# A change to a kernel

A Trainium2 kernel in raw Bass. Each change is traced through the code before it is run; then its result is given, and at the end why.

## The inputs

From the reference program:

~~~python
D_MODEL = 1024
BATCH = 1
SEQ = 1024
DEPTH = 1
HEAD_DIM = 64
N_Q_HEADS = 8
N_KV_HEADS = 2
Q_PER_KV = N_Q_HEADS // N_KV_HEADS
ATTN_WIDTH = N_Q_HEADS * HEAD_DIM
KV_WIDTH = N_KV_HEADS * HEAD_DIM
WINDOW = 128
BLOCK = 128
N_BUCKETS = 32
MAX_DISTANCE = 128
CONV_WIDTH = D_MODEL - ATTN_WIDTH
CONV_GROUPS = 8
CONV_K = 3
IN_PROJ_WIDTH = ATTN_WIDTH + 2 * KV_WIDTH + 3 * CONV_WIDTH
D_FF = -(-8 * D_MODEL // (3 * 256)) * 256
N_MOD = 6
EPS = 1e-6
NEG_INF = -1e30
kernel_name = "hymba_swa_sink_shortconv_adaln_block"
_drawn_inputs = setup_inputs
def setup_inputs(seed: int = 0) -> dict:
    key = jax.random.key(seed)
    ks = jax.random.split(key, 20)
    f32 = jnp.float32
    n = lambda k, shape, scale: (jax.random.normal(k, shape, f32) * scale)
    return {
        "x": n(ks[0], (BATCH, SEQ, D_MODEL), 1.0),
        "c": n(ks[1], (BATCH, D_MODEL), 1.0),
        "rel_bias": n(ks[2], (N_BUCKETS, N_Q_HEADS), 0.5),
        "w_ada": n(ks[3], (DEPTH, D_MODEL, N_MOD * D_MODEL), D_MODEL ** -0.5),
        "b_ada": n(ks[4], (DEPTH, N_MOD * D_MODEL), 0.01),
        "g_norm1": 1.0 + n(ks[5], (DEPTH, D_MODEL), 0.02),
        "w_in": n(ks[6], (DEPTH, D_MODEL, IN_PROJ_WIDTH), D_MODEL ** -0.5),
        "sinks": n(ks[7], (DEPTH, N_Q_HEADS), 1.0),
        "conv_w": n(ks[8], (DEPTH, CONV_K, CONV_WIDTH), CONV_K ** -0.5),
        "g_attn_out": 1.0 + n(ks[9], (DEPTH, ATTN_WIDTH), 0.02),
        "g_conv_out": 1.0 + n(ks[10], (DEPTH, CONV_WIDTH), 0.02),
        "w_out": n(ks[11], (DEPTH, D_MODEL, D_MODEL), D_MODEL ** -0.5),
        "g_norm2": 1.0 + n(ks[12], (DEPTH, D_MODEL), 0.02),
        "w_gu": n(ks[13], (DEPTH, D_MODEL, 2 * D_FF), D_MODEL ** -0.5),
        "w_down": n(ks[14], (DEPTH, D_FF, D_MODEL), D_FF ** -0.5),
        "g_final": 1.0 + n(ks[15], (D_MODEL,), 0.02),
    }
def setup_inputs(seed=0):
    import zlib
    import numpy as np
    out = dict(_drawn_inputs(seed))
    spreads = {}
    factors = {'b_ada': 3.245,
     'g_norm1': 3.761,
     'sinks': 29.827,
     'g_attn_out': 69.672,
     'g_conv_out': 68.246,
     'g_norm2': 14.32,
     'g_final': 21.585}
    for name, (base, spread) in spreads.items():
        noise = np.random.default_rng([zlib.crc32(name.encode()), seed]).standard_normal(out[name].shape)
        drawn = base * np.exp(spread * noise) if base else spread * noise
        out[name] = __import__('jax').numpy.asarray(drawn.astype(out[name].dtype))
    for name, factor in factors.items():
        out[name] = (out[name] * factor).astype(out[name].dtype)
    return out
~~~

## The kernel

This version passes the check below. Parts that the changes do not touch are left out, as marked.

~~~python
from contextlib import ExitStack
import concourse.bass as bass
from concourse import mybir
P = 128
SEQ = 1024
D = 1024
HEAD = 64
HQ = 8
HKV = 2
G = HQ // HKV
ATTN = HQ * HEAD
KVW = HKV * HEAD
CONV = D - ATTN
TAPS = 3
WIDTH_IN = ATTN + 2 * KVW + 3 * CONV
FF = 2816
BUCKETS = 32
WINDOW = 128
MAX_DISTANCE = 128
EPS = 1e-6
MASKED = -1e30
KC = D // P
NT = SEQ // P
HALF = 512
QC = ATTN // P
CC = CONV // P
NQKV = QC + 2
FIRST_LOWS = 2
GROUPS = KC // 2
SLOTS = 3
FG = FF // (2 * P)
DIAGS = 2 * WINDOW + P
V_COND, V_GN1, V_GAIN, V_TAPS = 0, KC, 2 * KC, 3 * KC
V_ROWS = V_TAPS + TAPS * CC
F32 = mybir.dt.float32
F32R = mybir.dt.float32r
I32 = mybir.dt.int32
ALU = mybir.AluOpType
ACT = mybir.ActivationFunctionType
AX = mybir.AxisListType
CONV_ORDER = list(range(QC, KC))
ATTN_ORDER = list(range(QC))
WO_ORDER = CONV_ORDER + ATTN_ORDER
WO_PLACE = [2, 3, 4, 5, 6, 7, 1, 0]
WO_EARLY = 3
WO_AT = {k: WO_PLACE[n] for n, k in enumerate(WO_ORDER)}
WO_BUF = [0, 0, 0, 1, 0, 2, 1, 0]
def hymba_layer(nc, x, c, rel_bias, w_ada, b_ada, g_norm1, w_in, sinks, conv_w, g_attn_out,
                g_conv_out, w_out, g_norm2, w_gu, w_down, g_final, bucket_table, out):
    ctx = ExitStack()
    with ctx:
        def sb(name, shape, dt=F32, stack=ctx):
            return stack.enter_context(nc.sbuf_tensor(name, shape, dt))
        def sem(name):
            return ctx.enter_context(nc.semaphore(name))
# ... lines 56 to 58 left out
        res = sb("res", [P, NT, KC, P])
        rows = sb("rows", [P, 4, D])
        ident = sb("ident", [P, P])
        ones = sb("ones", [P, P])
        vrow = sb("vrow", [V_ROWS, P])
        vcol = sb("vcol", [P, V_ROWS])
        cond = sb("cond", [P, KC])
        mod1 = sb("mod1", [P, 2 * KC])
# ... lines 67 to 85 left out
            bias = sb("bias", [P, HQ, 2 * P], F32, fa)
# ... lines 87 to 91 left out
        ada1_acc = cbuf[:, :, :].rearrange("p a n -> p (a n)")
# ... lines 93 to 97 left out
            xT = sb("xT", [P, KC, SEQ], F32, fs)
# ... lines 99 to 105 left out
        with ExitStack() as fc:
# ... lines 107 to 109 left out
            raw11 = sb("raw11", [P, KC, P], F32, fc)
            gu1 = sb("gu1", [P, 2, 2, KC, P], F32R, fc)
            wd = sb("wd", [P, 2, 2, D], F32R, fc)
            act = sb("act", [P, 2, 2, SEQ], F32R, fc)
            hid = sb("hid", [P, 2, HALF], F32, fc)
            wd_raw0 = sb("wd_raw0", [P, D], F32, fc)
            raw01 = sb("raw01", [P, KC, P], F32, fc)
            wd_raw1 = sb("wd_raw1", [P, D], F32, fc)
        gu_raw = [[raw00, raw01], [raw10, raw11]]
        gu = [gu0, gu1]
        wd_raw = [wd_raw0, wd_raw1]
        ps = ctx.enter_context(nc.psum_tensor("ps", [P, 8, HALF], F32))
        ps_scores = ps[:, 2:4, :].rearrange("p b (g k) -> p (b g) k", g=2)
        ps_pT = ps[:, 4:6, :].rearrange("p b (g c q) -> p (b g) c q", g=2, c=2)
        ps_pv = ps[:, 6, 0:G * HEAD].rearrange("p (g d) -> p g d", g=G)
        ps_col = ps[:, 6, 256:256 + CC * NT].rearrange("p (i t) -> p i t", i=CC)
        ps_turn = ps[:, 7, :].rearrange("p (c q) -> p c q", c=QC)
        diag_dram = nc.dram_tensor("diag_dram", (HQ, P, DIAGS), F32, kind="Internal").ap()
        names = """vec_loaded bias_row_loaded table_loaded gn2_loaded
            ident_made const_made vec_turned vec_copied cond_made x_summed x_scaled x_turned x_copied
            ada1_init ada1_added mod_summed mod_made
            h_full h_hi h_lo h_lo_done wi_lo_first
            wi_loaded wi_hi wi_lo proj_done proj_copied xc_used b_used
            ada3_init ada3_init_row ada3_added ada3_summed ada3_made
            ada2_init ada2_init_row ada2_added ada2_summed ada2_made ada2_rows_set
# ... lines 135 to 143 left out
        S = {n: sem(n) for n in names}
# ... lines 145 to 161 left out
        def wi_loads(n):
            if n < QC:
                return [(wi_raw[:, :, u * HEAD:(u + 1) * HEAD],
                         w_in_v[:, :, (u * QC + n) * HEAD:(u * QC + n + 1) * HEAD]) for u in range(HKV)]
            return [(wi_raw[:, k:k + KC // 2, :], w_in_v[:, k:k + KC // 2, n * P:(n + 1) * P]) for k in (0, KC // 2)]
        def triple_loads(i, j):
            first = ATTN + 2 * KVW + (CONV, 2 * CONV, 0)[j]
            return [(wi_raw[:, k:k + KC // 2, :],
                     w_in_v[:, k:k + KC // 2, first:first + CONV][:, :, bass.ds(i * P, P)]) for k in (0, KC // 2)]
        block = ctx.enter_context(nc.Block())
        @block.sync
        def _(sp):
# ... lines 174 to 179 left out
            sp.wait_ge(S["ada1_init"], 1)
            sp.dma_start(ada1_acc[0:1, :], b_ada[0:2 * D].rearrange("(a n) -> a n", a=1)).then_inc(S["bias_row_loaded"], 16)
            def wait_split(n):
                if isinstance(n, int) and n <= FIRST_LOWS:
                    sp.wait_ge(S["wi_lo_first"], n)
                else:
                    sp.wait_ge(S["wi_lo"], n - FIRST_LOWS)
            def load_wi(n, loads):
                if not (isinstance(n, int) and n == 0):
                    wait_split(n)
                for dst, src in loads:
                    sp.dma_start(dst, src).then_inc(S["wi_loaded"], 16)
            def load_ada1(g):
                for part in range(2):
                    for m in range(2):
                        sp.dma_start(ada1_raw[:, part, g, :, m, :],
                                     w_ada.rearrange("(a k p) n -> a p k n", a=2, p=P)[part][:, :, m * D + g * 2 * P:m * D + (g + 1) * 2 * P]).then_inc(
                            ada1_loaded[part][g], 16)
            load_wi(0, wi_loads(0))
            load_ada1(0)
            for t in range(NT):
                sp.dma_start(res[:, t, :, :].rearrange("p k n -> p (k n)"), x_t[t]).then_inc(x_loaded[t], 16)
            load_wi(1, wi_loads(1))
            load_ada1(1)
# ... lines 204 to 230 left out
            def ada3_load(i, k):
                if k >= 2:
                    sp.wait_ge(S["ada3_added"], KC * i + k - 1)
                sp.dma_start(ADA3_RAW[k % 2], w_ada[k * P:(k + 1) * P, bass.ds((i + 3) * D, D)].rearrange(
                    "p (t n) -> p t n", t=NT if k % 2 == 0 else 2)).then_inc(ada3_loaded[k % 2], 16)
# ... lines 236 to 263 left out
            for t in range(NT):
# ... lines 265 to 267 left out
                else:
                    sp.wait_ge(S["stg_lo"], t - 1)
                sp.dma_start(res[:, t, :, :].rearrange("p k n -> p (k n)"), x_t[t]).then_inc(x_loaded[t], 16)
            sp.wait_ge(S["wo_hi"], KC)
            sp.wait_ge(S["wo_lo"], KC - WO_EARLY)
            sp.dma_start(rows[:, 0, :], g_final.rearrange("(a n) -> a n", a=1).broadcast_to([P, D])).then_inc(S["gf_loaded"], 16)
            def load_gu(g, slot):
                for m in range(2):
                    sp.dma_start(gu_raw[slot][m][:],
                                 w_gu_v[:, m][:, :, bass.ds(g * 2 * P + slot * P, P)]).then_inc(gu_loaded[slot], 16)
            def load_wd(g):
                for cch in range(2):
                    sp.dma_start(wd_raw[cch][:], w_down[bass.ds((2 * g + cch) * P, P), :]).then_inc(wd_loaded[cch], 16)
# ... lines 281 to 291 left out
            for t in range(NT):
                if t < NT - 1:
                    sp.wait_ge(S["y_made"], t + 1)
                else:
                    sp.wait_ge(S["y_made_v"], 1)
                sp.dma_start(out_t[t], res[:, t, :, :].rearrange("p k n -> p (k n)")).then_inc(S["stored"], 16)
            sp.wait_ge(S["stored"], 16 * NT)
        @block.gpsimd
        def _(pool):
            pool.memset(ident[:], 0.0)
            pool.memset(ones[:], 1.0).then_inc(S["const_made"], 1)
            pool.drain()
            pool.affine_select(out=ident[:], in_=ident[:], compare_op=ALU.not_equal, fill=1.0, base=0,
                               pattern=[[-1, P]], channel_multiplier=1).then_inc(S["ident_made"], 1)
            for n in range(FIRST_LOWS):
                pool.wait_ge(S["wi_hi"], n + 1)
                pool.tensor_tensor(wi[:, n, 1, :, :], wi_raw[:], wi[:, n, 0, :, :], ALU.subtract).then_inc(S["wi_lo_first"], 1)
            for k in range(KC):
                pool.wait_ge(S["h_full"], k + 1)
                pool.tensor_tensor(h[:, 1, k, :], xT[:, k, :], h[:, 0, k, :], ALU.subtract).then_inc(S["h_lo"], 1)
            def stage_q(b, after):
                if after is not None:
                    pool.wait_ge(S["scores_done"], after)
                w = P if isinstance(b, int) and b == 0 else 2 * P
                pool.tensor_copy(ks[:, 2 * P - w:2 * P], qkv[:, QC, bass.ds((b + 1) * P - w, w)])
                pool.tensor_copy(qs[:], qkv[:, 0:QC, bass.ds(b * P, P)]).then_inc(S["q_staged"], 1)
            pool.wait_ge(S["proj_copied"], 2 * NQKV)
            pool.wait_ge(S["h_lo_done"], 1)
            stage_q(0, None)
            def wo_low_early(n):
                pool.wait_ge(S["wo_hi"], n + 1)
                pool.tensor_tensor(wo[:, WO_PLACE[n], 1, :], wo_raw[0][:], wo[:, WO_PLACE[n], 0, :], ALU.subtract).then_inc(S["wo_lo_early"], 1)
            def body(i, first, last):
                stage_q(2 * i + 1, 4 * i + 2)
# ... lines 326 to 344 left out
            def shift(t):
                pool.wait_ge(S["h2_scaled"], t + 1)
                pool.tensor_tensor(htmp[:], htmp[:], rows[:, 1, :], ALU.add).then_inc(S["h2_shifted"], 1)
            for t in range(2, NT):
                pool.wait_ge(S["stg_hi"], t + 1)
                pool.tensor_tensor(h[:, 1, :, t * P:(t + 1) * P], res[:, t, :, :], h[:, 0, :, t * P:(t + 1) * P],
                                   ALU.subtract).then_inc(S["stg_lo"], 1)
            for t in range(NT):
                shift(t)
# ... lines 354 to 363 left out
        def _(a):
            a.wait_ge(S["vec_copied"], 1)
            a.activation(cond[:], vcol[:, V_COND:V_COND + KC], ACT.Silu).then_inc(S["cond_made"], 1)
            def split_wi(n, slot):
                a.wait_ge(S["wi_loaded"], 32 * n + 32)
                if not (isinstance(n, int) and n < SLOTS):
                    a.wait_ge(S["proj_done"], 2 * (n - SLOTS + 1))
                a.activation(wi[:, slot, 0, :, :], wi_raw[:], ACT.Copy).then_inc(S["wi_hi"], 1)
            for t in range(NT):
                if t == 0:
                    split_wi(0, 0)
                a.wait_ge(x_loaded[t], 16)
                xt = res[:, t, :, :].rearrange("p k n -> p (k n)")
                a.activation(xT[:, 7 if t % 2 else 6, :], xt, ACT.Square, accum_out=sumsq[:, t:t + 1]).then_inc(S["x_summed"], 1)
                a.drain()
            for t in range(NT):
                a.wait_ge(S["x_turned"], t + 1)
                a.activation(xT[:, :, t * P:(t + 1) * P],
                             ps[:, 2 + 2 * (t % 2):4 + 2 * (t % 2), :].rearrange("p b (k n) -> p (b k) n", n=P),
                             ACT.Copy).then_inc(S["x_copied"], 1)
                if t == 3:
                    split_wi(1, 1)
            a.drain()
            for k in range(KC):
                a.wait_ge(S["mod_made"], k // 2 + 1)
                a.activation(h[:, 0, k, :], xT[:, k, :], ACT.Identity, scale=mod1[:, KC + k:KC + k + 1],
                             bias=mod1[:, k:k + 1]).then_inc(S["h_hi"], 1)
                a.activation(xT[:, k, :], xT[:, k, :], ACT.Identity, scale=mod1[:, KC + k:KC + k + 1],
                             bias=mod1[:, k:k + 1]).then_inc(S["h_full"], 1)
                if k == 1:
                    split_wi(2, 2)
            with a.Fori(0, 2) as i:
                for j in range(3):
                    for half in range(2):
                        a.wait_ge(S["proj_done"], (3 * i + j) * 2 + half + 1)
                        a.activation(qkv[:, bass.ds(3 * i + j, 1), half * HALF:(half + 1) * HALF].rearrange("p a n -> p (a n)"),
                                     ps[:, 2 * j + half, :], ACT.Copy).then_inc(S["proj_copied"], 1)
                    split_wi(3 * i + j + SLOTS, j)
            a.wait_ge(S["v_turned"], 1)
            a.activation(vtok[:], ps[:, 4:6, :].rearrange("p b (t n) -> p (b t) n", n=P), ACT.Copy).then_inc(S["v_copied"], 1)
            a.wait_ge(S["max_ready"], 1)
            def exps(u, b, width):
                a.wait_ge(S["max_ready"], u + 1)
                for g in range(G):
                    a.activation(s[:, b, g, 2 * P - width:2 * P], s[:, b, g, 2 * P - width:2 * P], ACT.Exp,
                                 bias=negmax[:, b, g:g + 1], accum_out=psum_p[:, b, g:g + 1])
                a.activation(esink[:, b, :], sinkarg[:, b, :], ACT.Exp).then_inc(S["probs_ready"], 1)
            def copy_pT(u, b, width):
                a.wait_ge(S["probs_turned"], u + 1)
                cs = slice(2 - width // P, 2)
                a.activation(pT[:, b, :, cs, :], ps_pT[:, :, cs, :], ACT.Copy).then_inc(S["probsT_copied"], 1)
            def copy_c(i, half):
                a.wait_ge(S["proj_done"], 2 * (NQKV + 3 * i) + half + 1)
                if half == 0 and not (isinstance(i, int) and i == 0):
                    a.wait_ge(S["conv_taps"], i)
                a.activation(cbuf[:, 0, half * HALF:(half + 1) * HALF], ps[:, 0 + half, :], ACT.Copy).then_inc(S["proj_copied"], 1)
            def copy_attnT(b):
                a.wait_ge(S["attn_turned"], b + 1)
                a.activation(res[:, bass.ds(b, 1), 0:QC, :].rearrange("p a c q -> p (a c) q"), ps_turn, ACT.Copy).then_inc(S["attnT_copied"], 1)
            def square_attn(b, u):
                a.wait_ge(S["pv_read"], u + 1)
                a.activation(junk, attn[:], ACT.Square, accum_out=sumsq[:, bass.ds(b, 1)]).then_inc(S["attn_squared"], 1)
                a.drain()
            junk = ps[:, 7, :]
            def stage_hi(t):
                a.activation(h[:, 0, :, t * P:(t + 1) * P], res[:, t, :, :], ACT.Copy).then_inc(S["stg_hi"], 1)
            def wo_high(n):
                a.wait_ge(S["wo_scaled"], n + 1)
                if n == 0:
                    a.wait_ge(S["q_staged"], NT)
                if n == WO_EARLY:
                    a.wait_ge(S["conv_summed"], CC)
                    a.wait_ge(S["proj_done"], 2 * (NQKV + 3 * CC))
                a.activation(wo[:, WO_PLACE[n], 0, :], wo_raw[WO_BUF[n]][:], ACT.Copy).then_inc(S["wo_hi"], 1)
            def body(i, first, last):
                u, b = 4 * i, 2 * i
# ... lines 440 to 479 left out
            def split_gu(g, slot, first=False):
                a.wait_ge(gu_loaded[slot], 32 * g + 32)
                if not first:
                    a.wait_ge(S["up_done"], 4 * (g - 1) + 2 * slot + 2)
                for m in range(2):
                    ins = a.activation(gu[slot][:, 0, m, :, :], gu_raw[slot][m][:], ACT.Copy)
                ins.then_inc(S["gu_hi"], 1)
            def square_x1(t):
                a.wait_ge(S["x1_done"], 2 * t + 2)
                a.activation(ps[:, 6:8, :].rearrange("p b n -> p (b n)"), res[:, bass.ds(t, 1), :, :].rearrange("p a k n -> p (a k n)"), ACT.Square,
                             accum_out=sumsq[:, bass.ds(t, 1)]).then_inc(S["x1_squared"], 1)
            def h2_high(t):
                a.wait_ge(S["h2_turned"], t + 1)
                a.activation(h[:, 0, :, t * P:(t + 1) * P], ps[:, 4:6, :].rearrange("p b (k n) -> p (b k) n", n=P), ACT.Copy).then_inc(S["h2_hi"], 1)
            a.wait_ge(S["x1_done"], 4)
            for t in range(NT):
# ... lines 496 to 504 left out
            def silu(n, half):
                a.wait_ge(S["gate_done"], 2 * n + half + 1)
                if not (isinstance(n, int) and n == 0):
                    a.wait_ge(S["act_lo"], 2 * n - 1 + half)
                a.activation(hid[:, half, :], ps[:, 2 * half, :], ACT.Silu).then_inc(S["silu_done"], 1)
            def act_high(n, slot, half):
                a.wait_ge(S["hid_done"], 2 * n + half + 1)
                a.activation(act[:, 0, slot, half * HALF:(half + 1) * HALF], hid[:, half, :], ACT.Copy).then_inc(S["act_hi"], 1)
            split_gu(0, 1, True)
            def wd_high(g, first):
                for cch in range(2):
                    a.wait_ge(S["wd_scaled"], 2 * g + cch + 1)
                    if not first:
                        a.wait_ge(S["down_done"], 2 * NT * g)
                    a.activation(wd[:, 0, cch, :], wd_raw[cch][:], ACT.Copy).then_inc(S["wd_hi"], 1)
            def ff(g, first, last):
                if not first:
                    wd_high(g, first)
                for slot in range(2):
                    for half in range(2):
                        silu(2 * g + slot, half)
                        act_high(2 * g + slot, slot, half)
                    if first and slot == 0:
                        wd_high(g, first)
                    if not last:
                        split_gu(g + 1, slot)
# ... lines 531 to 534 left out
            def scale_y(first_tile, end):
                for t in range(first_tile, end):
                    a.wait_ge(S["y_inv"], 1 if t < 4 else 2 if t < 6 else 3)
                    a.wait_ge(S["y_gained"], t + 1)
                    r = res[:, t, :, :].rearrange("p k n -> p (k n)")
                    a.activation(r, r, ACT.Copy, scale=inv[:, t:t + 1]).then_inc(S["y_made"], 1)
            a.wait_ge(S["act_lo"], 4 * FG)
            for t in range(NT):
# ... lines 543 to 550 left out
        def _(v):
            def inv_sqrt(dst, src, width, scale, done=None):
                m, y, w = nwt[:, 0, 0:width], nwt[:, 1, 0:width], nwt[:, 2, 0:width]
                v.tensor_scalar(m, src, scale, EPS, ALU.mult, ALU.add)
# ... lines 555 to 569 left out
                v.drain()
            v.memset(ada1_acc, 0.0).then_inc(S["ada1_init"], 1)
            v.memset(rows[:, 1, :], 1.0).then_inc(S["ada2_rows_set"], 1)
            v.memset(addend[:], 0.0)
            v.drain()
            v.memset(addend[:, 2:3], 1.0)
            v.wait_ge(S["vec_turned"], 1)
            v.tensor_copy(vcol[:], ps[:, 6, 0:V_ROWS]).then_inc(S["vec_copied"], 1)
            v.wait_ge(S["cond_made"], 1)
            v.wait_ge(S["bias_row_loaded"], 16)
            def wi_low(n, slot):
                v.wait_ge(S["wi_hi"], n + 1)
                v.tensor_tensor(wi[:, slot, 1, :, :], wi_raw[:], wi[:, slot, 0, :, :], ALU.subtract).then_inc(S["wi_lo"], 1)
            def ada1_add(g, ks):
                for k in ks:
                    if k % (KC // 2) == 0:
                        v.wait_ge(ada1_loaded[2 * k // KC][g], 32)
                    v.drain()
                    acc = ada1_acc.rearrange("p (m n) -> p m n", m=2)[:, :, g * 2 * P:(g + 1) * 2 * P]
                    ins = v.scalar_tensor_tensor(acc, ada1_raw[:, 2 * k // KC, g, k % (KC // 2), :, :], cond[:, k:k + 1], acc, ALU.mult, ALU.add)
                if k == KC - 1:
                    ins.then_inc(S["ada1_added"], 1)
            def mod(g):
                k = 2 * g
                v.wait_ge(S["mod_summed"], g + 1)
                v.tensor_copy(mod1[:, k:k + 2], ps[:, 7 - g % 2, k:k + 2])
                v.scalar_tensor_tensor(mod1[:, KC + k:KC + k + 2], ps[:, 7 - g % 2, KC + k:KC + k + 2], 1.0, vcol[:, V_GN1 + k:V_GN1 + k + 2],
                                       ALU.add, ALU.mult).then_inc(S["mod_made"], 1)
            def x_scale(first_tile, end):
                v.wait_ge(S["x_summed"], end)
                inv_sqrt(inv[:, first_tile:end], sumsq[:, first_tile:end], end - first_tile, 1.0 / D)
                for t in range(first_tile, end):
                    xt = res[:, t, :, :].rearrange("p k n -> p (k n)")
                    v.tensor_scalar(xt, xt, inv[:, t:t + 1], None, ALU.mult).then_inc(S["x_scaled"], 1)
            ada1_add(0, range(KC))
            x_scale(0, NT // 2)
            mod(0)
            x_scale(NT // 2, NT)
            ada1_add(1, range(KC))
            wi_low(2, 2)
            mod(1)
            ada1_add(2, range(KC))
            mod(2)
            ada1_add(3, range(KC))
            mod(3)
            v.drain()
            v.wait_ge(S["h_lo"], KC)
            v.memset(den[:], 1.0).then_inc(S["h_lo_done"], 1)
            v.wait_ge(S["mod_summed"], GROUPS)
            v.memset(ada2_acc, 0.0).then_inc(S["ada2_init"], 1)
            def ada2_add(k):
                v.drain()
                v.wait_ge(ada2_loaded[k % 4], 16 * (k // 4) + 16)
                v.scalar_tensor_tensor(ada2_acc, ADA2_RAW[k % 4], cond[:, k:k + 1], ada2_acc,
                                       ALU.mult, ALU.add).then_inc(S["ada2_added"], 1)
            wi_low(3, 0)
            v.wait_ge(S["diag_summed"], 1)
            v.tensor_tensor(diag, ps[0:HQ, 7, 0:DIAGS], diag, ALU.add).then_inc(S["diag_made"], 1)
            v.tensor_scalar(nsink[:], sink[:], -1.0, None, ALU.mult)
# ... lines 629 to 643 left out
            def softmax_head(u, b, width, kv):
# ... lines 645 to 648 left out
                v.scalar_tensor_tensor(s[:, b, :, cols], ps_scores[:, :, cols], HEAD ** -0.5,
                                       bias[:, kv * G:(kv + 1) * G, cols], ALU.mult, ALU.add).then_inc(S["scores_read"], 1)
                v.drain()
                v.tensor_reduce(den[:], s[:, b, :, cols], AX.X, ALU.max)
# ... lines 653 to 656 left out
            def normalise(u, b, kv):
                v.wait_ge(S["probs_ready"], u + 1)
                v.tensor_tensor(rden[:], psum_p[:, b, :], esink[:, b, :], ALU.add)
                v.drain()
                v.reciprocal(rden[:], rden[:])
                v.drain()
                v.wait_ge(S["pv_done"], u + 1)
                v.tensor_tensor(attn[:, kv * G * HEAD:(kv + 1) * G * HEAD].rearrange("p (g d) -> p g d", g=G), ps_pv,
                                rden[:].rearrange("p (g a) -> p g a", a=1).broadcast_to([P, G, HEAD]),
                                ALU.mult).then_inc(S["pv_read"], 1)
            def gate_c(i, half):
                v.wait_ge(S["proj_done"], 2 * (NQKV + 3 * i + 1) + half + 1)
                v.wait_ge(S["proj_copied"], 2 * NQKV + 2 * i + half + 1)
                u = cbuf[:, 0, half * HALF:(half + 1) * HALF]
                v.tensor_tensor(u, ps[:, half, :], u, ALU.mult).then_inc(S["xc_used"], 1)
            def taps(i):
                v.wait_ge(S["conv_base"], i + 1)
                for lag in (1, 2):
                    if lag == 2:
                        v.drain()
                    y = cbuf[:, 1, lag:SEQ]
                    ins = v.scalar_tensor_tensor(y, cbuf[:, 0, 0:SEQ - lag], vcol[:, bass.ds(V_TAPS + (2 - lag) * CC + i, 1)], y,
                                                 ALU.mult, ALU.add)
                ins.then_inc(S["conv_taps"], 1)
                v.drain()
            def gate_b(i, half):
                v.wait_ge(S["proj_done"], 2 * (NQKV + 3 * i + 2) + half + 1)
                t0 = half * NT // 2
                v.tensor_tensor(res[:, t0:t0 + NT // 2, bass.ds(QC + i, 1), :].rearrange("p t a n -> p t (a n)"),
                                ps[:, half, :].rearrange("p (t n) -> p t n", n=P),
                                cbuf[:, 1, half * HALF:(half + 1) * HALF].rearrange("p (t n) -> p t n", n=P),
                                ALU.mult).then_inc(S["b_used"], 1)
            def ada3_add(i, k):
                v.drain()
                if k == 0:
                    v.wait_ge(S["ada3_init_row"], 16 * i + 16)
                v.wait_ge(ada3_loaded[k % 2], 64 * i + 16 * (k // 2) + 16)
                acc = ADA3_ACC[k % 2]
                v.scalar_tensor_tensor(acc, ADA3_RAW[k % 2], cond[:, k:k + 1], acc, ALU.mult, ALU.add).then_inc(S["ada3_added"], 1)
            def ada3_row(i):
                v.wait_ge(S["ada3_summed"], i + 1)
                v.memset(rows[:, 3, :], 1.0)
                v.drain()
                row = rows[:, bass.ds(i + 1, 1), :].rearrange("p a n -> p (a n)")
                v.scalar_tensor_tensor(row, ps[:, 4:6, :].rearrange("p b n -> p (b n)"), addend[:, bass.ds(i + 1, 1)], row,
                                       ALU.add, ALU.mult).then_inc(S["ada3_made"], 1)
            def wo_scale(n):
                k, b = WO_ORDER[n], WO_BUF[n]
                v.wait_ge(wo_loaded[b], 16 * WO_BUF[:n + 1].count(b))
                raw = wo_raw[b][:]
                v.scalar_tensor_tensor(raw, raw, vcol[:, V_GAIN + k:V_GAIN + k + 1], rows[:, 0, :], ALU.mult, ALU.mult).then_inc(S["wo_scaled"], 1)
            def wo_low(n):
                v.wait_ge(S["wo_hi"], n + 1)
                v.tensor_tensor(wo[:, WO_PLACE[n], 1, :], wo_raw[WO_BUF[n]][:], wo[:, WO_PLACE[n], 0, :], ALU.subtract).then_inc(S["wo_lo"], 1)
            def body(i, first, last):
                u = 4 * i
# ... lines 713 to 743 left out
                if last:
# ... lines 745 to 747 left out
                    for t in range(2):
                        v.wait_ge(S["stg_hi"], t + 1)
                        v.tensor_tensor(h[:, 1, :, t * P:(t + 1) * P], res[:, t, :, :], h[:, 0, :, t * P:(t + 1) * P],
                                        ALU.subtract).then_inc(S["stg_lo_first"], 1)
                    normalise(u + 3, 1, 1)
                else:
# ... lines 754 to 776 left out
            def gu_low(g, slot):
                v.wait_ge(S["gu_hi"], 2 * g + slot + 1)
                for m in range(2):
                    ins = v.tensor_tensor(gu[slot][:, 1, m, :, :], gu_raw[slot][m][:], gu[slot][:, 0, m, :, :], ALU.subtract)
                ins.then_inc(S["gu_lo"], 1)
            def norm2(t):
                v.wait_ge(S["x1_squared"], t + 1)
                inv_sqrt(rden[:, 0:1], sumsq[:, t:t + 1], 1, 1.0 / D)
                if t:
                    v.wait_ge(S["h2_turned"], t)
                v.scalar_tensor_tensor(htmp[:], res[:, t, :, :].rearrange("p k n -> p (k n)"), rden[:, 0:1], rows[:, 2, :],
                                       ALU.mult, ALU.mult).then_inc(S["h2_scaled"], 1)
            def h2_low(t):
                v.wait_ge(S["h2_hi"], t + 1)
                v.tensor_tensor(h[:, 1, :, t * P:(t + 1) * P], ps[:, 4:6, :].rearrange("p b (k n) -> p (b k) n", n=P),
                                h[:, 0, :, t * P:(t + 1) * P], ALU.subtract).then_inc(S["h2_lo"], 1)
            def add_out(t):
                v.wait_ge(x_loaded[t], 32)
                for half in range(2):
                    v.wait_ge(S["out_done"], 2 * t + half + 1)
                    bank = 4 * (t == 1) + 2 * half
                    r = res[:, t, half * 4:half * 4 + 4, :].rearrange("p k n -> p (k n)")
                    v.scalar_tensor_tensor(r, ps[:, bank, :], inv[:, NT + t:NT + t + 1], r, ALU.mult, ALU.add)
                    v.drain()
                    v.scalar_tensor_tensor(r, ps[:, bank + 1, :], inv[:, t:t + 1], r, ALU.mult, ALU.add).then_inc(S["x1_done"], 1)
# ... lines 802 to 819 left out
            def times_up(n, slot, half):
                v.wait_ge(S["silu_done"], 2 * n + half + 1)
                v.wait_ge(S["up_done"], 2 * n + half + 1)
                v.tensor_tensor(hid[:, half, :], ps[:, 2 * half + 1, :], hid[:, half, :], ALU.mult).then_inc(S["hid_done"], 1)
                v.wait_ge(S["act_hi"], 2 * n + half + 1)
                v.tensor_tensor(act[:, 1, slot, half * HALF:(half + 1) * HALF], hid[:, half, :],
                                act[:, 0, slot, half * HALF:(half + 1) * HALF], ALU.subtract).then_inc(S["act_lo"], 1)
            def add_down(g, t, half):
                m = 2 * t + half
                v.wait_ge(S["down_done"], 2 * NT * g + m + 1)
                r = res[:, t, half * 4:half * 4 + 4, :].rearrange("p k n -> p (k n)")
                v.tensor_tensor(r, ps[:, 4 + m % 4, :], r, ALU.add).then_inc(S["res_added"], 1)
            gu_low(0, 1)
            def wd_low(g):
                for cch in range(2):
                    v.wait_ge(S["wd_hi"], 2 * g + cch + 1)
                    v.tensor_tensor(wd[:, 1, cch, :], wd_raw[cch][:], wd[:, 0, cch, :], ALU.subtract).then_inc(S["wd_lo"], 1)
            def ff(g, last, first=False):
                if not first:
# ... lines 839 to 859 left out
            def inv_y(first_tile, end):
                v.wait_ge(S["y_squared"], end)
                inv_sqrt(inv[:, first_tile:end], sumsq[:, first_tile:end], end - first_tile, 1.0 / D, S["y_inv"])
# ... lines 863 to 867 left out
        def _(pe):
            def product(o, lhs, rhs, ks, first, last):
                ins = None
                for n, k in enumerate(ks):
                    for m, (a_, b_) in enumerate(((0, 0), (0, 1), (1, 0))):
                        ins = pe.matmul(o, lhs(a_, k), rhs(b_, k), start=first and n == 0 and m == 0,
                                        stop=last and n == len(ks) - 1 and m == 2)
                return ins
            pe.wait_ge(S["vec_loaded"], 80)
            pe.wait_ge(S["ident_made"], 1)
            pe.transpose(ps[:, 6, 0:V_ROWS], vrow[:], ident[0:V_ROWS, 0:V_ROWS]).then_inc(S["vec_turned"], 1)
            def mod_sum(g):
                if g >= 2:
                    pe.wait_ge(S["mod_made"], g - 1)
                pe.wait_ge(S["ada1_added"], g + 1)
                for n in (2 * g, 2 * g + 1, KC + 2 * g, KC + 2 * g + 1):
                    ins = pe.matmul(ps[:, 7 - g % 2, n:n + 1], ada1_acc[:, n * P:(n + 1) * P], ones[:, 0:1], start=True, stop=True)
                ins.then_inc(S["mod_summed"], 1)
            def project(bank, slot, half):
                ins = product(ps[:, bank, :], lambda a_, k: wi[:, slot, a_, k, :],
                              lambda b_, k: h[:, b_, k, half * HALF:(half + 1) * HALF], range(KC), True, True)
                ins.then_inc(S["proj_done"], 1)
            def project_group(n, g, b_):
                for k in (2 * g, 2 * g + 1):
                    if n == 0:
                        pe.wait_ge(S["h_lo" if b_ else "h_hi"], k + 1)
                    for half in range(2):
                        for a_ in ((0,) if b_ else (0, 1)):
                            ins = pe.matmul(ps[:, 2 * n + half, :], wi[:, n, a_, k, :], h[:, b_, k, half * HALF:(half + 1) * HALF],
                                            start=k == 0 and b_ == 0 and a_ == 0, stop=k == KC - 1 and b_ == 1)
                        if k == KC - 1 and b_ == 1:
                            ins.then_inc(S["proj_done"], 1)
            for t in range(NT):
                pe.wait_ge(S["x_scaled"], t + 1)
                if t >= 2:
                    pe.wait_ge(S["x_copied"], t - 1)
                for k in range(KC):
                    ins = pe.transpose(ps[:, 2 + 2 * (t % 2) + k // 4, (k % 4) * P:(k % 4 + 1) * P], res[:, t, k, :], ident[:])
                ins.then_inc(S["x_turned"], 1)
                if t == 1:
                    pe.wait_ge(S["const_made"], 1)
                    pe.wait_ge(S["vec_copied"], 1)
                    mod_sum(0)
            for g in range(GROUPS):
                for n in range(SLOTS):
                    if g == 0:
                        if n < FIRST_LOWS:
                            pe.wait_ge(S["wi_lo_first"], n + 1)
                        else:
                            pe.wait_ge(S["wi_lo"], n + 1 - FIRST_LOWS)
                        if n == 1:
                            pe.wait_ge(S["x_copied"], NT)
                    project_group(n, g, 0)
                if g < GROUPS - 1:
                    mod_sum(g + 1)
                for n in range(SLOTS):
                    project_group(n, g, 1)
            pe.wait_ge(S["table_loaded"], 64)
            pe.wait_ge(S["mod_made"], GROUPS)
            pe.matmul(ps[0:HQ, 7, 0:DIAGS], rtab[:], btab, start=True, stop=True).then_inc(S["diag_summed"], 1)
            for n in range(SLOTS, NQKV):
                pe.wait_ge(S["wi_lo"], n + 1 - FIRST_LOWS)
                for half in range(2):
                    pe.wait_ge(S["proj_copied"], 2 * (n - SLOTS) + half + 1)
                    project(2 * (n - SLOTS) + half, n % SLOTS, half)
                if n == NQKV - 2:
                    pe.wait_ge(S["ada2_added"], KC)
                    pe.wait_ge(S["diag_made"], 1)
                    for half in range(2):
                        ins = pe.matmul(ps[:, 6 + half, :], ones[:], ada2_acc[:, half * HALF:(half + 1) * HALF], start=True, stop=True)
                    ins.then_inc(S["ada2_summed"], 1)
            pe.wait_ge(S["proj_copied"], 2 * NQKV)
# ... lines 940 to 942 left out
            def scores(u, b, kv, w):
                pe.wait_ge(S["q_staged"], b + 1)
                if not (isinstance(u, int) and u == 0):
                    pe.wait_ge(S["scores_read"], u)
                r = slice(kv * HEAD, (kv + 1) * HEAD)
                for g in range(G):
                    ins = pe.matmul(ps_scores[:, g, 2 * P - w:2 * P], qs[r, g, :], ks[r, 2 * P - w:2 * P], start=True, stop=True)
                ins.then_inc(S["scores_done"], 1)
            def turn_probs(u, buf, w):
                pe.wait_ge(S["probs_ready"], u + 1)
                if not (isinstance(u, int) and u == 0):
                    pe.wait_ge(S["probsT_copied"], u)
                else:
                    pe.wait_ge(S["v_copied"], 1)
                for g in range(G):
                    for cch in range(2 - w // P, 2):
                        ins = pe.transpose(ps_pT[:, g, cch, :], s[:, buf, g, cch * P:(cch + 1) * P], ident[:])
                ins.then_inc(S["probs_turned"], 1)
            def pv(u, b, buf, kv, w):
                pe.wait_ge(S["probsT_copied"], u + 1)
                if not (isinstance(u, int) and u == 0):
                    pe.wait_ge(S["pv_read"], u)
                chunks = range(2 - w // P, 2)
                for g in range(G):
                    for cch in chunks:
                        vals = vtok[:, bass.ds(b - 1 + cch, 1), kv * HEAD:(kv + 1) * HEAD].rearrange("p a d -> p (a d)")
                        ins = pe.matmul(ps_pv[:, g, :], pT[:, buf, g, cch, :], vals, start=cch == chunks[0], stop=cch == 1)
                ins.then_inc(S["pv_done"], 1)
            def turn_attn(b, u):
                pe.wait_ge(S["pv_read"], u + 1)
                pe.wait_ge(S["attn_squared"], b + 1)
                if not (isinstance(b, int) and b == 0):
                    pe.wait_ge(S["attnT_copied"], b)
                for q in range(QC):
                    ins = pe.transpose(ps_turn[:, q, :], attn[:, q * P:(q + 1) * P], ident[:])
                ins.then_inc(S["attn_turned"], 1)
            def sum_conv(i):
                pe.wait_ge(S["conv_squared"], i + 1)
                for t in range(NT):
                    ins = pe.matmul(ps_col[:, bass.ds(i, 1), t:t + 1].rearrange("p a t -> p (a t)"), cbuf[:, 1, t * P:(t + 1) * P], ones[:, 0:1],
                                    start=True, stop=True)
                ins.then_inc(S["conv_summed"], 1)
            def segment(i, g):
                j, half = g // 2, g % 2
                if half == 0:
                    pe.wait_ge(S["wi_lo"], NQKV + 3 * i + j + 1 - FIRST_LOWS)
                if j == 0 and isinstance(i, int) and i == 0:
                    pe.wait_ge(S["proj_copied"], 2 * NQKV - 1 + half)
# ... lines 991 to 997 left out
            def out_part(t, half, k, bank):
                part = WO_ORDER.index(k)
                m = part // QC
                return product(ps[:, bank + 2 * half + m, :], lambda a_, kk: h[:, a_, kk, t * P:(t + 1) * P],
                               lambda b_, kk: wo[:, WO_AT[kk], b_, half * HALF:(half + 1) * HALF], [k],
                               part % QC == 0, part % QC == QC - 1)
            def ada3_sum(i):
                pe.wait_ge(S["ada3_added"], KC * (i + 1))
                pe.wait_ge(S["probsT_copied"], 4 * i + 4)
                for half in range(2):
                    ins = pe.matmul(ps[:, 4 + half, :], ones[:], rows[:, 3, half * HALF:(half + 1) * HALF], start=True, stop=True)
                ins.then_inc(S["ada3_summed"], 1)
# ... lines 1010 to 1051 left out
            def turn_h2(t):
                pe.wait_ge(S["h2_shifted"], t + 1)
                if t == 0:
                    pe.wait_ge(S["x1_done"], 4)
                else:
                    pe.wait_ge(S["h2_lo"], t)
                for k in range(KC):
                    ins = pe.transpose(ps[:, 4 + k // 4, (k % 4) * P:(k % 4 + 1) * P], htmp[:, k * P:(k + 1) * P], ident[:])
                ins.then_inc(S["h2_turned"], 1)
# ... lines 1061 to 1086 left out
            def gate_up(n, slot, half, first):
                for m, done in enumerate((S["gate_done"], S["up_done"])):
# ... lines 1089 to 1093 left out
                    product(ps[:, 2 * half + m, :], lambda a_, k: gu[slot][:, a_, m, k, :],
                            lambda b_, k: h[:, b_, k, half * HALF:(half + 1) * HALF], range(KC), True, True).then_inc(done, 1)
                    if first and half == 0:
                        if m == 1:
# ... lines 1098 to 1100 left out
            def down(g, first):
                pe.wait_ge(S["wd_lo"], 2 * g + 2)
                for t in range(NT):
                    if t % 4 == 0:
                        pe.wait_ge(S["act_lo"], 4 * g + 3 + t // 4)
                    for half in range(2):
                        m = 2 * t + half
                        if not (first and m < 4):
                            pe.wait_ge(S["res_added"], 2 * NT * g + m - 3)
                        product(ps[:, 4 + m % 4, :], lambda a_, cch: act[:, a_, cch, t * P:(t + 1) * P],
                                lambda b_, cch: wd[:, b_, cch, half * HALF:(half + 1) * HALF], range(2), True, True).then_inc(S["down_done"], 1)
            def ff(g, first):
                for slot in range(2):
                    pe.wait_ge(S["gu_lo"], 2 * g + slot + 1)
                    for half in range(2):
                        gate_up(2 * g + slot, slot, half, first and slot == 0)
                down(g, first)
# ... lines 1118 to 1136 left out
_INS = ["x", "c", "rel_bias", "w_ada", "b_ada", "g_norm1", "w_in", "sinks", "conv_w", "g_attn_out",
        "g_conv_out", "w_out", "g_norm2", "w_gu", "w_down", "g_final"]
def kernel(**inputs):
# ... lines 1140 to 1144 left out
    for name in _INS + ["bucket_table"]:
# ... lines 1146 to 1149 left out
        args.append(nc.dram_tensor(f"in_{name}", a.shape, F32, kind="ExternalInput").ap())
    out = nc.dram_tensor("out_0", (SEQ, D), F32, kind="ExternalOutput").ap()
# ... lines 1152 to 1155 left out
~~~

## The check

Each version is built for the chip and then run in the instruction-level simulator with its race detector on. The run must end, and the outputs must be finite and agree with the reference within bounds. A version can fail by a data race, a semaphore race, a deadlock, NaN or inf, wrong values, a read of memory that it has not written, or a refusal by the build. The simulator fills memory that was never written with NaN and refuses most reads of bytes that still belong to an earlier tile.

## Change 1, to the kernel above

~~~diff
--- before.py
+++ after.py
@@ -38,6 +38,8 @@
 ALU = mybir.AluOpType
 ACT = mybir.ActivationFunctionType
 AX = mybir.AxisListType
+PIECES = [(k, slice(half * HALF, (half + 1) * HALF)) for half in range(2) for k in range(2)]
+PIECES += [(k, slice(0, SEQ)) for k in range(2, KC)]
 CONV_ORDER = list(range(QC, KC))
 ATTN_ORDER = list(range(QC))
 WO_ORDER = CONV_ORDER + ATTN_ORDER
@@ -119,6 +121,8 @@
         gu = [gu0, gu1]
         wd_raw = [wd_raw0, wd_raw1]
         ps = ctx.enter_context(nc.psum_tensor("ps", [P, 8, HALF], F32))
+        def x_banks(t):
+            return ps[:, 4:6, :] if t % 2 == 0 else ps[:, 1:4:2, :]
         ps_scores = ps[:, 2:4, :].rearrange("p b (g k) -> p (b g) k", g=2)
         ps_pT = ps[:, 4:6, :].rearrange("p b (g c q) -> p (b g) c q", g=2, c=2)
         ps_pv = ps[:, 6, 0:G * HEAD].rearrange("p (g d) -> p g d", g=G)
@@ -306,9 +310,9 @@
             for n in range(FIRST_LOWS):
                 pool.wait_ge(S["wi_hi"], n + 1)
                 pool.tensor_tensor(wi[:, n, 1, :, :], wi_raw[:], wi[:, n, 0, :, :], ALU.subtract).then_inc(S["wi_lo_first"], 1)
-            for k in range(KC):
-                pool.wait_ge(S["h_full"], k + 1)
-                pool.tensor_tensor(h[:, 1, k, :], xT[:, k, :], h[:, 0, k, :], ALU.subtract).then_inc(S["h_lo"], 1)
+            for n, (k, tokens) in enumerate(PIECES):
+                pool.wait_ge(S["h_full"], n + 1)
+                pool.tensor_tensor(h[:, 1, k, tokens], xT[:, k, tokens], h[:, 0, k, tokens], ALU.subtract).then_inc(S["h_lo"], 1)
             def stage_q(b, after):
                 if after is not None:
                     pool.wait_ge(S["scores_done"], after)
@@ -376,21 +380,28 @@
                 xt = res[:, t, :, :].rearrange("p k n -> p (k n)")
                 a.activation(xT[:, 7 if t % 2 else 6, :], xt, ACT.Square, accum_out=sumsq[:, t:t + 1]).then_inc(S["x_summed"], 1)
                 a.drain()
-            for t in range(NT):
+            def copy_xT(t):
                 a.wait_ge(S["x_turned"], t + 1)
-                a.activation(xT[:, :, t * P:(t + 1) * P],
-                             ps[:, 2 + 2 * (t % 2):4 + 2 * (t % 2), :].rearrange("p b (k n) -> p (b k) n", n=P),
-                             ACT.Copy).then_inc(S["x_copied"], 1)
-                if t == 3:
-                    split_wi(1, 1)
+                a.activation(xT[:, :, t * P:(t + 1) * P], x_banks(t).rearrange("p b (k n) -> p b k n", n=P), ACT.Copy).then_inc(S["x_copied"], 1)
+            def make_h(n):
+                k, tokens = PIECES[n]
+                a.wait_ge(S["mod_made"], k // 2 + 1)
+                a.activation(h[:, 0, k, tokens], xT[:, k, tokens], ACT.Identity, scale=mod1[:, KC + k:KC + k + 1],
+                             bias=mod1[:, k:k + 1]).then_inc(S["h_hi"], 1)
+                a.activation(xT[:, k, tokens], xT[:, k, tokens], ACT.Identity, scale=mod1[:, KC + k:KC + k + 1],
+                             bias=mod1[:, k:k + 1]).then_inc(S["h_full"], 1)
+            for t in range(NT // 2):
+                copy_xT(t)
+            split_wi(1, 1)
             a.drain()
-            for k in range(KC):
-                a.wait_ge(S["mod_made"], k // 2 + 1)
-                a.activation(h[:, 0, k, :], xT[:, k, :], ACT.Identity, scale=mod1[:, KC + k:KC + k + 1],
-                             bias=mod1[:, k:k + 1]).then_inc(S["h_hi"], 1)
-                a.activation(xT[:, k, :], xT[:, k, :], ACT.Identity, scale=mod1[:, KC + k:KC + k + 1],
-                             bias=mod1[:, k:k + 1]).then_inc(S["h_full"], 1)
-                if k == 1:
+            make_h(0)
+            make_h(1)
+            for t in range(NT // 2, NT):
+                copy_xT(t)
+            a.drain()
+            for n in range(2, len(PIECES)):
+                make_h(n)
+                if n == 3:
                     split_wi(2, 2)
             with a.Fori(0, 2) as i:
                 for j in range(3):
@@ -606,8 +617,8 @@
             mod(0)
             x_scale(NT // 2, NT)
             ada1_add(1, range(KC))
+            mod(1)
             wi_low(2, 2)
-            mod(1)
             ada1_add(2, range(KC))
             mod(2)
             ada1_add(3, range(KC))
@@ -887,39 +898,51 @@
                 ins = product(ps[:, bank, :], lambda a_, k: wi[:, slot, a_, k, :],
                               lambda b_, k: h[:, b_, k, half * HALF:(half + 1) * HALF], range(KC), True, True)
                 ins.then_inc(S["proj_done"], 1)
-            def project_group(n, g, b_):
+            def project_group(n, g, b_, halves=(0, 1)):
                 for k in (2 * g, 2 * g + 1):
                     if n == 0:
-                        pe.wait_ge(S["h_lo" if b_ else "h_hi"], k + 1)
-                    for half in range(2):
+                        pe.wait_ge(S["h_lo" if b_ else "h_hi"], k + 1 + 2 * (1 if g else halves[-1]))
+                    for half in halves:
                         for a_ in ((0,) if b_ else (0, 1)):
                             ins = pe.matmul(ps[:, 2 * n + half, :], wi[:, n, a_, k, :], h[:, b_, k, half * HALF:(half + 1) * HALF],
                                             start=k == 0 and b_ == 0 and a_ == 0, stop=k == KC - 1 and b_ == 1)
                         if k == KC - 1 and b_ == 1:
                             ins.then_inc(S["proj_done"], 1)
-            for t in range(NT):
+            def turn_x(t):
                 pe.wait_ge(S["x_scaled"], t + 1)
                 if t >= 2:
                     pe.wait_ge(S["x_copied"], t - 1)
                 for k in range(KC):
-                    ins = pe.transpose(ps[:, 2 + 2 * (t % 2) + k // 4, (k % 4) * P:(k % 4 + 1) * P], res[:, t, k, :], ident[:])
+                    ins = pe.transpose(x_banks(t)[:, k // 4, (k % 4) * P:(k % 4 + 1) * P], res[:, t, k, :], ident[:])
                 ins.then_inc(S["x_turned"], 1)
-                if t == 1:
-                    pe.wait_ge(S["const_made"], 1)
-                    pe.wait_ge(S["vec_copied"], 1)
-                    mod_sum(0)
-            for g in range(GROUPS):
+            turn_x(0)
+            turn_x(1)
+            pe.wait_ge(S["const_made"], 1)
+            pe.wait_ge(S["vec_copied"], 1)
+            mod_sum(0)
+            for t in range(2, 6):
+                turn_x(t)
+            pe.wait_ge(S["wi_lo_first"], 1)
+            project_group(0, 0, 0, (0,))
+            pe.wait_ge(S["wi_lo_first"], 2)
+            project_group(1, 0, 0, (0,))
+            turn_x(6)
+            turn_x(7)
+            project_group(0, 0, 1, (0,))
+            project_group(1, 0, 1, (0,))
+            mod_sum(1)
+            pe.wait_ge(S["x_copied"], NT)
+            for b_ in range(2):
+                for n in range(2):
+                    project_group(n, 0, b_, (1,))
+            pe.wait_ge(S["wi_lo"], 1)
+            project_group(2, 0, 0)
+            project_group(2, 0, 1)
+            for g in range(1, GROUPS):
                 for n in range(SLOTS):
-                    if g == 0:
-                        if n < FIRST_LOWS:
-                            pe.wait_ge(S["wi_lo_first"], n + 1)
-                        else:
-                            pe.wait_ge(S["wi_lo"], n + 1 - FIRST_LOWS)
-                        if n == 1:
-                            pe.wait_ge(S["x_copied"], NT)
+                    if n == SLOTS - 1 and g < GROUPS - 1:
+                        mod_sum(g + 1)
                     project_group(n, g, 0)
-                if g < GROUPS - 1:
-                    mod_sum(g + 1)
                 for n in range(SLOTS):
                     project_group(n, g, 1)
             pe.wait_ge(S["table_loaded"], 64)
~~~

### Trace

1. The hunks in order:
- Constants: `PIECES` has 10 entries: (0, tokens 0:512), (1, 0:512), (0, 512:1024), (1, 512:1024), then k=2..7 over all tokens.
- `x_banks(t)`: banks 4,5 for even t, `ps[:, 1:4:2, :]` (banks 1,3) for odd t.
- Pool: the `h_lo` loop runs over 10 pieces instead of 8 chunks.
- Scalar: `copy_xT` and `make_h` replace two loops. `h_hi` and `h_full` now reach 10. The order is copies 0-3, `split_wi(1, 1)`, drain, pieces 0-1, copies 4-7, drain, pieces 2-9, with `split_wi(2, 2)` after piece 3.
- Vector: `mod(1)` moves ahead of `wi_low(2, 2)`.
- Tensor: `project_group` takes `halves`. Transposes, group 0 and the `mod_sum` calls are interleaved.

2. Does the PIECES arithmetic match the PE waits? The wait is `k + 1 + 2 * (1 if g else halves[-1])`. For g=0 and halves (0,), k=0,1 gives 1,2: pieces 0,1, tokens 0:512. For (1,) it gives 3,4: pieces 2,3. For g=1, k=2 gives 5, which is piece 4. For g=3, k=7 gives 10, the last piece. The wait stands under `n == 0`; groups 1 and 2 follow on the same queue. `project_group(2, 0, 0)` needs both halves of k=0,1, and `project_group(0, 0, b_, (1,))` has already waited for 4 on both semaphores. The counts fit.

3. PSUM banks. Slot 0 half 0 writes bank 0 and slot 1 half 0 writes bank 2. Neither bank is in `x_banks`, so turns 6 and 7 (banks 4,5 and 1,3) do not touch the open sums. ScalarE may read banks 1,3 or 4,5 while PE writes 0 or 2: different banks. Half 1 of slots 0,1 writes banks 1,3 after `pe.wait_ge(S["x_copied"], NT)`. Slot 2 writes banks 4,5 after the same wait.

4. Reuse between turns. `turn_x(t)` waits for `x_copied` at t-1 when t>=2. Turn 2 rewrites banks 4,5 after copy 0; turn 5 rewrites 1,3 after 4 copies, so copy 3 is done; turn 7 waits for 6, so copy 5 is done. Turn 0 writes banks 4,5 and turn 1 banks 1,3, whereas the vector transpose used bank 6. No overlap remains.

5. Accumulation flags. `start=k == 0 and b_ == 0 and a_ == 0` fires once per bank: bank 0 at its first half-0 matmul, bank 1 at its first half-1 matmul, likewise for the others. The Trainium skill's PSUM page says that such a start clears written-bits over the whole 2 KiB bank in the written quadrants, so transposes and `mod_sum` in other banks leave bank 0 alone. `stop` and `proj_done` sit at k=7, b_=1, reached only with g=3 and both halves: 2 increments for each n, 6 in all, n-major as `2 * j + half` expects. Every (n, half, k) gets terms (a=0,1; b=0) and (a=0; b=1) once.

6. `mod_sum`. Calls: 0 after turn 1, 1 before the `x_copied` wait, 2 at g=1 n=2, 3 at g=2 n=2; g=3 is excluded. Banks are 7,6,7,6. Call 1 writes bank 6, whose `vcol` reader is covered by the `vec_copied` wait. Call 2 waits for `mod_made` 1 and call 3 for 2, so the former readers are finished. The diagonal matmul on bank 7 waits for `mod_made` 4.

7. Does the new order form a cycle? Scalar piece 0 needs `mod_made` 1. Vector makes it after `x_scale(0, 4)` and `mod_summed` 1, and PE issues that after turn 1. Copies 2,3 need turns 2,3, which need only `x_scaled` 4 and copies 0,1. `split_wi(1, 1)` needs `wi_loaded` 64; sync waits for `wi_lo_first` 1, which Pool gives after `wi_hi` 1. Turns 4,5 need `x_scaled` 5,6, made after `mod(0)`. PE's `wi_lo_first` 2 needs `wi_hi` 2, issued before piece 0. Turn 6 needs `x_copied` 5: copy 4 follows piece 1 and turn 4 is already issued. This stretch closes.

8. Later stretch. PE waits for `h_lo` 2, Pool's first two pieces after `h_full` 2. `mod_sum(1)` needs `ada1_added` 2, which vector issues after `x_scale(4, 8)`. `mod(1)` needs `mod_summed` 2 and no wi load of slot 2. Scalar pieces 2,3 need only `mod_made` 1. Then `split_wi(2, 2)` gives `wi_hi` 3, vector gives `wi_lo` 1, and PE goes on. Piece 4 needs `mod_made` 2, already available. Piece 6 (k=4) needs 3: `mod_sum(2)` follows only groups needing `h_hi` 6, `h_lo` 4 and `ada1_added` 3. Piece 8 (k=6) needs 4: `mod_sum(3)` needs `h_hi` 8, pieces 6,7. No cycle.

9. SBUF order on ScalarE. Pieces 0,1 read `xT[:, 0:2, 0:512]`, written by copies 0-3, with `a.drain()` between. Copies 4-7 write tokens 512 and up, disjoint from the in-place writes of pieces 0,1. Pieces 2 on follow the second drain. The in-place activation reads its own input before rewriting it, and Pool waits for `h_full`. The square junk in `xT[:, 6:8]` precedes the copies and is drained.

10. The new ScalarE operand. The source is [128, 2, 4, 128] with bank step 1024 elements for odd t; the destination stays [128, 8, 128]. Both hold 1024 elements in the same order: b=0,k=0..3 then b=1, matching `x_banks(t)[:, k // 4, (k % 4) * P:...]`. Three free dimensions fit the engine's operand pattern. Would a shape comparison refuse unequal splits? The Trainium skill does not say, and no printed line has such a pair, so this is a residual risk rather than a finding.

11. A count left behind: `v.wait_ge(S["h_lo"], KC)` still waits for 8, but `h_lo` now ends at 10. Pieces 8,9 (k=6,7) may still be read from `xT[:, 6:8]` when `h_lo_done` is raised. Who relies on it? The printed consumer is Pool before `stage_q(0, None)`, which also waits for `proj_copied` 12; those copies follow projections whose PE chain waited for `h_lo` 10. That consumer stays ordered.

12. Vector after the stale wait: `den` is set to 1.0, then `ada2_acc` is cleared after `mod_summed` 4. That extra wait fits a buffer shared with `ada1_acc` in cbuf, though its definition is left out. `wi_low(3, 0)` waits for `wi_hi` 4, issued after `proj_done` 2, hence after `h_lo` 10. The diag work waits for `diag_summed`, also after all groups. Only `den`, and sync loads in the left-out lines 204-230 that might wait on `h_lo_done`, could meet `xT[:, 6:8]`. The layout and those loads are not printed, so no overlap is established.

13. The moved `mod(1)`: it reads bank 6 after `mod_summed` 2 and writes `mod1` columns 2,3 and 10,11, which pieces 0,1 (k=0,1 columns) do not read. `wi_low(2, 2)` still precedes sync's reload, which `wait_split(3)` gates on `wi_lo` 1.

14. Weighing. Banks, flags, counts and cross-engine waits close. The riskiest spot is the stale `KC` threshold: if a left-out load lands on `xT[:, 6:8]` behind `h_lo_done`, a data race comes first. The printed consumer is closed by `pe.wait_ge(S["h_lo" if b_ else "h_hi"], k + 1 + 2 * (1 if g else halves[-1]))`, reaching 10 before any `proj_done`. The second risk is the unequal dimension split in `copy_xT`. The riskiest new access, half 1 into banks 1 and 3, is closed by `pe.wait_ge(S["x_copied"], NT)`. The forecast is a pass, with a considerable reserve for the race.

Verdict before the run: it passes the check (chance of passing: 57 in 100).

### Result

The version read memory that it had not written, or went out of bounds.

~~~text
RuntimeError: Attempt to read data for sbuf tensor xT (id: 41) accessed memory that's potentially conflicting with
  - attn (line 55, 
~~~

## Trying a fix

Steps 11 and 14 found it: `h_lo` ends at 10, yet vector's wait for `KC` passes at 8, before pieces 8 and 9 read `xT`. The message, cut after "line 55,", names `attn` as the overlapping tensor. Counting whole chunks again also restores any left-out wait.

~~~diff
--- before.py
+++ after.py
@@ -133,5 +133,5 @@
             ident_made const_made vec_turned vec_copied cond_made x_summed x_scaled x_turned x_copied
             ada1_init ada1_added mod_summed mod_made
-            h_full h_hi h_lo h_lo_done wi_lo_first
+            h_full h_hi h_lo h_lo_first h_lo_done wi_lo_first
             wi_loaded wi_hi wi_lo proj_done proj_copied xc_used b_used
             ada3_init ada3_init_row ada3_added ada3_summed ada3_made
@@ -313,5 +313,6 @@
             for n, (k, tokens) in enumerate(PIECES):
                 pool.wait_ge(S["h_full"], n + 1)
-                pool.tensor_tensor(h[:, 1, k, tokens], xT[:, k, tokens], h[:, 0, k, tokens], ALU.subtract).then_inc(S["h_lo"], 1)
+                pool.tensor_tensor(h[:, 1, k, tokens], xT[:, k, tokens], h[:, 0, k, tokens],
+                                   ALU.subtract).then_inc(S["h_lo_first" if n < 2 else "h_lo"], 1)
             def stage_q(b, after):
                 if after is not None:
@@ -902,5 +903,8 @@
                 for k in (2 * g, 2 * g + 1):
                     if n == 0:
-                        pe.wait_ge(S["h_lo" if b_ else "h_hi"], k + 1 + 2 * (1 if g else halves[-1]))
+                        if b_:
+                            pe.wait_ge(S["h_lo" if g or halves[-1] else "h_lo_first"], k + 1)
+                        else:
+                            pe.wait_ge(S["h_hi"], k + 1 + 2 * (1 if g else halves[-1]))
                     for half in halves:
                         for a_ in ((0,) if b_ else (0, 1)):
~~~

Pieces 0 and 1 now raise `h_lo_first`; pieces 2 to 9 raise `h_lo` eight times, so `KC` again means that every chunk of `xT` has been read. PE's waits become 1 and 2 on `h_lo_first`, then `k + 1` on `h_lo`. One more semaphore is needed. A left-out wait on another changed count, or a refusal of the unequal split in `copy_xT`, could still appear, but a pass is likelier. Chance of passing: 83 in 100.

The patched version passed the check.

The run confirms that restoring `KC` as the full count of `h_lo` cures the fault; no chip ran it. The cost is one semaphore; the pieces stay. "restores any left-out wait" is too broad and guesses at left-out lines: it holds for waits on `h_lo` only, since `h_hi` and `h_full` still end at 10. Raising vector's threshold is another place to mend, untried here.

## Why change 1 failed

The deciding rule comes from the code: a threshold that releases a buffer must cover every read that nothing else orders before the reuse. In the starting kernel `KC` was exactly the number of Pool's increments, so the wait covered the last read of `xT`.

On a chip no printed wait holds the reuse back either, and the Trainium skill's overview says the engines synchronize only through semaphores. A late read could take the other tensor's data and give wrong `h` (not run).

The trace in hindsight. Step 11 counted the stale line correctly, but then asked only about the printed consumer, Pool before `stage_q(0, None)`, and closed it through `proj_copied`. Step 12 went on to "no overlap is established", and step 14 turned that into a pass. Its sentence "Banks, flags, counts and cross-engine waits close" was false: the count in vector's wait did not close.

Step 12 did not show from the printed lines that only `den` and sync loads behind `h_lo_done` could meet `xT[:, 6:8]`. The wait for `mod_summed` 4 before the `ada2_acc` memset adds nothing, because `mod(3)` has already waited for it. That memset, and whatever follows `ada2_init`, is held back from the last reads of `xT` only by the stale threshold, and the place of `ada2_acc` is not printed. The cut message does not settle which write took the bytes. The printed write of `attn`, in `normalise`, waits for `pv_done`, which PE raises only after its wait for `h_lo` 10, so the early write was another one, either left out or to a place that is not printed.

The unchecked assumption was that no reuse, printed or left out, relied on the wait. The printed code spoke against that: `v.wait_ge(S["h_lo"], KC)` stood directly before `h_lo_done`, and `xT` is allocated on the stack `fs` while `bias` is on `fa`, which suggests regions used in turn.

Step 11 did not say which engines read pieces 8 and 9. Besides Pool's subtract, ScalarE's pieces 8 and 9 wait for `mod_made` 4, raised just before this wait, so they were exposed too. The second risk, the unequal split in `copy_xT`, is still in the patched version and was not refused.

To carry over. When a loop is cut into more pieces, recount every wait on its semaphore, and treat a threshold left at the old count as releasing the buffer before its last readers until every later use of those bytes is seen to be ordered by another route; one ordered consumer is not enough.
